# A change to a kernel

A Trainium2 kernel in Tile. Each change is traced through the code before it is run; then its result is given, and at the end why.

## The inputs

From the reference program:

~~~python
D_MODEL = 1024
BATCH = 1
SEQ = 1024
DEPTH = 1
DEC_BATCH = 8
DEC_SEQ = 4
PAST_LEN = 4096
PAGE_SIZE = 128
GDN_HEADS = 8
GDN_DK = 64
GDN_DV = 64
GDN_CONV = 4
GDN_CHUNK = 64
GDN_QK_DIM = GDN_HEADS * GDN_DK
GDN_V_DIM = GDN_HEADS * GDN_DV
GDN_CONV_DIM = 2 * GDN_QK_DIM + GDN_V_DIM
MLA_HEADS = 8
MLA_NOPE = 64
MLA_ROPE = 32
MLA_V = 64
MLA_KV_RANK = 128
MLA_Q_DIM = MLA_HEADS * (MLA_NOPE + MLA_ROPE)
ROPE_THETA = 10000.0
ATTN_Q_BLOCK = 128
MIX_WIDTH = GDN_V_DIM + MLA_HEADS * MLA_V
IN_SPLITS = (GDN_CONV_DIM, GDN_V_DIM, GDN_HEADS, GDN_HEADS, MLA_Q_DIM, MLA_KV_RANK, MLA_ROPE)
IN_DIM = sum(IN_SPLITS)
D_FF = 2816
N_MOD = 9
NORM_EPS = 1e-6
kernel_name = "hybrid_gdn_mla_macaron_adaln_step"
~~~

The reference program's inputs, by name, type and shape:

~~~text
x_prompt: float32 [1, 1024, 1024]
x_sample: float32 [8, 4, 1024]
cache_ckv: float32 [1, 320, 128, 128]
cache_krope: float32 [1, 320, 128, 32]
state_conv: float32 [1, 8, 3, 1536]
state_gdn: float32 [1, 8, 8, 64, 64]
page_table: int32 [8, 32]
c_prompt: float32 [1, 1024]
c_sample: float32 [8, 1024]
ada_w: float32 [1, 1024, 9216]
ada_b: float32 [1, 9216]
norm_ffn1: float32 [1, 1024]
ffn1_wi: float32 [1, 1024, 5632]
ffn1_wo: float32 [1, 2816, 1024]
norm_mix: float32 [1, 1024]
w_in: float32 [1, 1024, 2992]
gdn_conv_w: float32 [1, 4, 1536]
gdn_a_log: float32 [1, 8]
gdn_dt_bias: float32 [1, 8]
gdn_norm: float32 [1, 64]
mla_qn_norm: float32 [1, 64]
mla_qr_norm: float32 [1, 32]
mla_ckv_norm: float32 [1, 128]
mla_kr_norm: float32 [1, 32]
mla_kn_norm: float32 [1, 64]
mla_w_uk: float32 [1, 128, 8, 64]
mla_w_uv: float32 [1, 128, 8, 64]
w_out: float32 [1, 1024, 1024]
norm_ffn2: float32 [1, 1024]
ffn2_wi: float32 [1, 1024, 5632]
ffn2_wo: float32 [1, 2816, 1024]
~~~

## The kernel

This version passes the check below. Parts that the changes do not touch are left out, as marked.

~~~python
from contextlib import ExitStack
import numpy as np
import concourse.bass as bass
import concourse.tile as tile
from concourse import mybir
F32 = mybir.dt.float32
F32R = mybir.dt.float32r
I32 = mybir.dt.int32
AF = mybir.ActivationFunctionType
ALU = mybir.AluOpType
AX = mybir.AxisListType
PSUM = bass.MemoryType.PSUM
DRAM = bass.MemoryType.DRAM
P = 128
D = 1024
KT = D // P
NP = 1024
NSEQ = 8
NQ = 4
NS = NSEQ * NQ
NT = NP + NS
NB = 3
BW = NT // NB
NTL = 9
NMOD = 9
NROW = 1 + NSEQ
EPS = 1e-6
# ... lines 28 to 38 stand in the diff
class Banks:
    def __init__(self, **pools):
        self.pools = pools
    def tile(self, shape, dtype, tag, name):
        return self.pools[tag].tile(shape, dtype, tag=tag, name=name)
class Kernel:
    def __init__(self, tc, ins, outs, dbg=None):
        self.tc, self.nc, self.i, self.o = tc, tc.nc, ins, outs
# ... lines 47 to 50 left out
    def pool(self, name, **kw):
        return self.ctx.enter_context(self.tc.tile_pool(reuse_waits="tile", name=name, **kw))
    def split(self, raw, shape, lo_eng=None):
# ... lines 54 to 56 left out
        nc.scalar.copy(hi, raw)
# ... lines 58 to 61 left out
    def load_cols(self, w, c0, n):
        raw = self.wraw.tile([P, KT, P], F32, tag="wraw", name="wraw")
        self.nc.sync.dma_start(out=raw[:, :, :n], in_=w[:, c0:c0 + n].rearrange("(k p) c -> p k c", p=P))
        return raw
    def load_rows(self, w, r0):
        raw = self.wraw.tile([P, D], F32, tag="wraw", name="wraw")
        self.nc.sync.dma_start(out=raw, in_=w[r0:r0 + P, :])
        return raw
    def mm3(self, out, whi, wlo, ahi, alo, first, last):
# ... lines 71 to 73 left out
        nc.tensor.matmul(out, wlo, ahi, start=False, stop=last)
# ... lines 75 to 86 left out
    def weights(self):
        e = ExitStack()
        self.wraw = e.enter_context(self.tc.tile_pool(reuse_waits="tile", name="wraw", bufs=3))
        self.wsp = e.enter_context(self.tc.tile_pool(reuse_waits="tile", name="wsp", bufs=1))
        return e
    def residents(self):
        e = ExitStack()
        xp = e.enter_context(self.tc.tile_pool(reuse_waits="tile", name="xp", bufs=1, side="right"))
# ... lines 95 to 97 left out
        return tp.tile(shape, F32, tag="r", name=name, bufs=self.rbufs)
    def segs(self, c0, n):
        out, at = [], c0
        while at < c0 + n:
            b = at // BW
            m = min((b + 1) * BW, c0 + n) - at
            out.append((b, at - b * BW, m, at - c0))
# ... lines 105 to 152 left out
    def ada(self, m0, nm, tp, ps, tag, bufs=0):
# ... lines 154 to 156 left out
        for j in range(2 * nm):
            c0 = m0 * D + j * 512
            for kp in range(4):
                raw = (tp.tile([P, 2, 512], F32, tag="adaw", name="adaw", bufs=bufs) if bufs
                       else self.wraw.tile([P, 2, 512], F32, tag="wraw", name="adaw"))
                nc.sync.dma_start(out=raw, in_=w[kp * 256:(kp + 1) * 256, c0:c0 + 512].rearrange("(k p) c -> p k c", p=P))
# ... lines 163 to 168 left out
        nc.scalar.copy(row[:np_], acc[:np_])
# ... lines 170 to 173 left out
        for j in range(2 * nm):
            m, k0 = m0 + j // 2, (j % 2) * 4
            nc.vector.tensor_tensor(out=self.modT[:, m, k0:k0 + 4, :], in0=pt[:, :, j, 0:NROW],
                                    in1=bias[:, m, k0:k0 + 4].unsqueeze(2).to_broadcast([P, 4, NROW]), op=ALU.add)
        for m in range(m0, m0 + nm):
# ... lines 179 to 188 left out
    def norm(self, mscale, mshift, tp, ps, between=None):
        nc = self.nc
        W = BW // 4
        ss = ps.tile([P, 512], F32, tag="C", name="ss")
# ... lines 193 to 211 left out
        for b in range(NB):
            x = self.xb[b]
            rb = ps.tile([P, 512], F32, tag="B" if b == 2 else "C", name="rb")
# ... lines 215 to 219 left out
            if n < BW:
# ... lines 221 to 226 left out
                nc.scalar.copy(hi[:, :, n:], t)
                nc.vector.tensor_tensor(out=lo[:, :, n:], in0=t, in1=f(hi[:, :, n:]), op=ALU.subtract)
            for k in range(KT):
# ... lines 230 to 233 left out
                if k in LOP:
                    nc.scalar.activation(t[:, :n], t[:, :n], AF.Identity, bias=sh)
                    nc.scalar.copy(hi[:, k, :n], t[:, :n])
# ... lines 237 to 241 left out
    def residual(self, b, d, m, ps, tp):
        nc = self.nc
        x = self.xb[b]
        n = BW if b < NB - 1 else BW - NS
        nc.vector.scalar_tensor_tensor(out=x[:, d, :n], in0=ps[:, :n], scalar=self.modT[:, m, d, 0:1], in1=x[:, d, :n],
                                       op0=ALU.mult, op1=ALU.add)
        if n < BW:
            t = tp.tile([P, NS], F32, tag="rt", name="rt", bufs=2)
# ... lines 250 to 256 stand in the diff
        def up(ff):
            gw = self.split(self.load_cols(wi, ff * P, P), (KT, P))
            uw = self.split(self.load_cols(wi, F + ff * P, P), (KT, P))
            res = []
            for b in range(NB):
                pg = ps.tile([P, 2, 512], F32, tag="A", name="pg")
                for g, (whi, wlo) in enumerate((gw, uw)):
                    for k in range(KT):
                        self.mm3(pg[:, g, :BW], whi[:, k, :], wlo[:, k, :], self.hhi[b][:, k, :], self.hlo[b][:, k, :], k == 0, k == KT - 1)
                    if g == 0:
                        hook(3.5)
                s = tp.tile([P, BW], F32, tag="fs", name="fs", bufs=2)
                nc.scalar.activation(s, pg[:, 0, :BW], AF.Silu)
                a = tp.tile([P, BW], F32, tag="fa", name="fa", bufs=2)
                nc.vector.tensor_tensor(out=a, in0=s, in1=pg[:, 1, :BW], op=ALU.mult)
                hl = tp.tile([P, 2, BW], F32R, tag="a", name="ahl", bufs=8)
                nc.scalar.copy(hl[:, 0], a)
                nc.vector.tensor_tensor(out=hl[:, 1], in0=a, in1=f(hl[:, 0]), op=ALU.subtract)
# ... lines 275 to 281 stand in the diff
                    po = ps.tile([P, 512], F32, tag="B", name="po")
                    for n, (ff, act) in enumerate(chunk):
                        self.mm3(po[:, :BW], ws[n][0][:, d * P:(d + 1) * P], ws[n][1][:, d * P:(d + 1) * P],
# ... lines 285 to 291 stand in the diff
        for c in chunks:
            cur = []
            for n, ff in enumerate(c):
                cur.append((ff, up(ff)))
# ... lines 296 to 305 stand in the diff
                for k in range(4):
                    nc.tensor.transpose(pt[:n, k, :], self.xb[b][:, 4 * g + k, cb:cb + n], self.ident)
                nc.vector.tensor_copy(yt[:n, 512 * g:512 * g + 512], pt[:n].rearrange("p a b -> p (a b)"))
            for r, m, p, t0 in parts:
                nc.sync.dma_start(out=self.rows_of(self.o["y_prompt"], self.o["y_sample"], p, t0, m), in_=yt[r:r + m])
    def key_tables(self, tp, ps, tag):
        nc, i = self.nc, self.i
# ... lines 313 to 331 left out
    def split_small(self, src, name, tmp, pool):
        nc = self.nc
        raw = tmp([P, 512], "sraw")
# ... lines 335 to 343 left out
    def proj_weights(self, eng=None):
# ... lines 345 to 347 left out
        m = sum(n for _, n in pieces)
        raw = self.wraw.tile([P, KT, P], F32, tag="wraw", name="wraw")
        at = 0
        for c0, n in pieces:
            nc.sync.dma_start(out=raw[:, :, at:at + n], in_=w[:, c0:c0 + n].rearrange("(k p) c -> p k c", p=P))
# ... lines 353 to 355 left out
        nc.scalar.copy(hi[:, :, :m], raw[:, :, :m])
        (eng or nc.gpsimd).tensor_tensor(out=lo[:, :, :m], in0=raw[:, :, :m], in1=f(hi[:, :, :m]), op=ALU.subtract)
        return hi, lo, m
    def proj(self, evac, ps, post=None):
        self.waiting.append((evac, post))
# ... lines 361 to 363 left out
        while self.worder and len(self.wready) < 3:
            self.wready.append(self.proj_weights())
        for b in range(NB):
            for (evac, post), (hi, lo, m) in zip(self.waiting, self.wready):
# ... lines 368 to 371 left out
                if b == NB - 1 and post is not None:
                    (self.active if n == 1 else self.held).append(post)
                if n == 1:
                    self.hook()
        del self.wready[:n]
        self.waiting = []
    def hook(self):
        done = object()
        for g in list(self.active):
            if next(g, done) is done:
                self.active.remove(g)
    def to_row(self, row):
        def evac(b, pp, m):
            self.nc.scalar.copy(row[:m, b * BW:(b + 1) * BW], pp[:m, :BW])
        return evac
    def to_tokens(self, row, m, ps, sink):
        nc = self.nc
        for t0, n, sz in ((0, 4, P), (4, 4, P), (8, 1, NS)):
            pt = ps.tile([P, 4, P], F32, tag="B", name="ptk")
            for t in range(n):
                c0 = (t0 + t) * P
                nc.tensor.transpose(pt[:sz, t, :m], row[:m, c0:c0 + sz], self.ident[:m, :m])
            sink(t0, n, sz, pt)
    def rsqrt(self, y, v, t):
        nc = self.nc
        nc.vector.tensor_scalar(y.bitcast(I32), v.bitcast(I32), -0.5, float(0x5f3759df), ALU.mult, ALU.add)
        for _ in range(3):
# ... lines 399 to 401 left out
    def pow_rs(self, out, ss, n, scale, tp, post=None, bufs=2):
# ... lines 403 to 412 left out
    def mixer_consts(self, mp, tp, ps):
# ... lines 414 to 418 left out
        self.convw = mp.tile([P, 4, 12], F32, name="convw")
        nc.vector.tensor_copy(self.convw, pt[:, 0, 0:48].rearrange("p (j m) -> p j m", m=12))
        st = tp.tile([24, 1536], F32, tag="stc", name="stc")
        nc.scalar.dma_start(out=st, in_=i["state_conv"][0].rearrange("s j c -> (s j) c"))
        self.stT = mp.tile([P, 12, 24], F32, name="stT")
        pt = ps.tile([P, 512], F32, tag="B", name="pt")
        for m in range(12):
# ... lines 426 to 431 stand in the diff
            setattr(self, nm, t)
        self.cpsel = mp.tile([P, 2, P], F32, name="cpsel")
        nc.vector.memset(self.cpsel, 0.0)
        for cp in range(2):
            nc.vector.memset(self.cpsel[cp * 64:cp * 64 + 64, cp, :], 1.0)
        self.g_q = mp.tile([P, 96], F32, name="g_q")
        for n, nm, d in ((0, "mla_qn_norm", 64), (64, "mla_qr_norm", 32)):
            nc.scalar.dma_start(out=self.g_q[:, n:n + d], in_=i[nm][0].rearrange("(o n) -> o n", o=1).to_broadcast([P, d]))
        self.g_ckv = self.bcast_load(mp, i["mla_ckv_norm"][0], P, "g_ckv")
        self.g_kr = self.bcast_load(mp, i["mla_kr_norm"][0], 32, "g_kr")
        self.g_kn = self.bcast_load(mp, i["mla_kn_norm"][0], 64, "g_kn")
        self.g_alog = self.bcast_load(mp, i["gdn_a_log"][0], H, "g_alog")
        self.g_dt = self.bcast_load(mp, i["gdn_dt_bias"][0], H, "g_dt")
    def gates(self, row, mp, tp, ps):
        nc = self.nc
        tb = mp.tile([P, NTL, 48], F32, name="tb")
# ... lines 448 to 453 left out
        sh = [P, NTL, H]
        new = lambda name: mp.tile(sh, F32, name=name)
# ... lines 456 to 478 left out
        al = mp.tile([P, H], F32, name="al")
# ... lines 480 to 488 left out
        self.gc = mp.tile([P, 8, H], F32, name="gc")
# ... lines 490 to 492 left out
        self.egc = mp.tile([P, 8, H], F32, name="egc")
# ... lines 494 to 496 left out
        self.ekd = mp.tile([P, 8, H], F32, name="ekd")
        nc.scalar.activation(self.ekd.rearrange("p t h -> p (t h)"), kd, AF.Exp)
        self.begc = mp.tile([P, 8, H], F32, name="begc")
        nc.vector.tensor_tensor(out=self.begc, in0=self.egc, in1=self.beta[:, 0:8, :], op=ALU.mult)
        self.eglS = mp.tile([P, 8, 2, 4], F32, name="eglS")
# ... lines 502 to 505 left out
        pb = ps.tile([P, 512], F32, tag="B", name="pb")
        bt = self.beta[:, 0:8, :].rearrange("p t h -> p (t h)")
        for cp in range(2):
            q = slice(cp * 64, cp * 64 + 64)
            nc.tensor.matmul(pb[q, 0:64], bt[q, :], self.ident[q, q], start=True, stop=True)
        nc.vector.tensor_copy(self.bi, pb[:, 0:64])
        nc.vector.tensor_copy(self.betaK, self.beta[:, 0:8, :])
        self.alpha = mp.tile([NS, H], F32, name="alpha")
# ... lines 514 to 516 left out
    def decay(self, m, mp, tp, ps):
# ... lines 518 to 542 left out
    def conv(self, m, tp, ps, post):
        nc = self.nc
        W = NP + 3 + 7 * NSEQ
        raw = self.r(tp, [P, W], "raw")
        sraw = raw[:, NP + 3:].rearrange("p (s r) -> p s r", r=7)
        def evac(b, pp, mm):
            n = BW if b < NB - 1 else BW - NS
            nc.scalar.copy(raw[:, 3 + b * BW:3 + b * BW + n], pp[:, :n])
            if n < BW:
                nc.scalar.copy(sraw[:, :, 3:7], pp[:, n:BW].rearrange("p (s q) -> p s q", q=NQ))
        self.proj(evac, ps, post(raw))
    def taps(self, m, raw, tp):
# ... lines 555 to 562 stand in the diff
        n = W - 3
        nc.scalar.activation(y[:, :n], raw[:, 0:n], AF.Copy, scale=self.convw[:, 0, m:m + 1])
        for j in range(1, 4):
            nc.vector.scalar_tensor_tensor(out=y[:, :n], in0=raw[:, j:j + n], scalar=self.convw[:, j, m:m + 1], in1=y[:, :n],
                                           op0=ALU.mult, op1=ALU.add)
        nc.scalar.activation(raw[:, :NP], y[:, :NP], AF.Silu)
        nc.scalar.activation(raw[:, NP:NT].rearrange("p (s q) -> p s q", q=NQ), y[:, NP + 3:W].rearrange("p (s r) -> p s r", r=7)[:, :, 0:4], AF.Silu)
        return raw, y
    def tok_l2(self, yt, post, tp, ps):
        nc = self.nc
        tok = self.r(tp, [P, NTL, 2, 64], "tok")
        ss = tp.tile([P, NTL * 2], F32, tag="tss", name="tss", bufs=2)
        nc.gpsimd.memset(ss[:, 16:18], 1.0)
        def sink(t0, n, sz, pt):
# ... lines 577 to 580 left out
            nc.scalar.copy(tok[:sz, t0:t0 + n].rearrange("p t r d -> p t (r d)"), pv)
        self.to_tokens(yt, P, ps, sink)
        rs = tp.tile([P, NTL * 2], F32, tag="trs", name="trs", bufs=2)
        self.pow_rs(rs, ss, NTL * 2, 1.0, tp, post)
# ... lines 585 to 594 left out
    def channels(self, tok, ps, out):
        nc = self.nc
        for g in range(2):
# ... lines 598 to 600 left out
            nc.scalar.copy(out[:, 512 * g:512 * (g + 1)], pt)
    def pair_products(self, lT, rT, dm, ps):
        nc = self.nc
        for r in range(2):
            pk = ps.tile([P, 8, 64], F32, tag="B", name="pk")
            q = slice(r * 64, r * 64 + 64)
            for t in range(8):
                for cp in range(2):
                    c0 = t * P + cp * 64
                    nc.tensor.matmul(pk[cp * 64:cp * 64 + 64, t, :], lT[q, c0:c0 + 64], rT[q, c0:c0 + 64], start=True, stop=True)
# ... lines 611 to 616 left out
    def dram(self):
        dp = self.pool("dram", bufs=1, space=DRAM)
# ... lines 619 to 622 left out
        self.qr_d = t("qr_d", [NTL, P, 768])
        self.v_d = t("v_d", [8, P, 512])
        self.a_d = t("a_d", [P, 8, H, 64])
        self.t_d = t("t_d", [P, 2, 32, 32])
        self.tn_d = t("tn_d", [P, 32, 32])
        self.smp_d = t("smp_d", [3, NQ, NSEQ, 512])
        self.smps_d = t("smps_d", [2, NQ, NSEQ, H])
        self.smpo_d = t("smpo_d", [NQ, NSEQ, 512])
        self.z_d = t("z_d", [4, P, NT])
# ... lines 632 to 646 stand in the diff
        dm = self.load_dm(m, tp)
# ... lines 648 to 663 stand in the diff
        self.nc.sync.dma_start(out=kT, in_=self.kT_d[m])
        dm = self.load_dm(m, tp)
        yield
        self.channels(qd, ps, yt)
        self.nc.sync.dma_start(out=self.qd_d[m], in_=yt[:, :NP])
        yield
        self.to_dram(self.qk_d, m, self.pair_products(kT, qT, dm, ps))
    def load_dm(self, m, tp):
        dm = self.r(tp, [P, 8, 2, 64], "dml")
        self.nc.sync.dma_start(out=dm.rearrange("p t r i -> p (t r i)"), in_=self.dm_d[m])
        return dm
# ... lines 675 to 681 stand in the diff
                for r in range(2):
                    nc.vector.tensor_tensor(out=tok[:, t0:t0 + n, r, :], in0=pt[:, 0:n, r * 64:r * 64 + 64],
                                            in1=self.beta[:, t0:t0 + n, 2 * m + r].unsqueeze(2).to_broadcast([P, n, 64]), op=ALU.mult)
            else:
                nc.vector.tensor_copy(tok[:sz, 8].rearrange("p r d -> p (r d)"), pt[:sz, 0, :])
        self.to_tokens(yt, P, ps, sink)
        self.to_dram(self.vb_d, m, tok[:, 0:8])
        self.smp_out(2, m, tok)
    def invert(self, tp, rp):
        nc = self.nc
        M = tp.tile([P, 2, 32, 32], F32, name="M")
        low = self.r(rp, [P, 32, 32], "low")
        nc.sync.dma_start(out=low.rearrange("p a b -> p (a b)"), in_=self.i["k_low"].to_broadcast([P, 1024]))
        for b in range(2):
            for cp in range(2):
                r = cp * 64 + b * 32
                with nc.allow_non_contiguous_dma(reason="rows of 32 words"):
                    nc.sync.dma_start(out=M[cp * 64:cp * 64 + 64, b], in_=self.a_d[r:r + 32, :, :, b * 32:b * 32 + 32].rearrange("j t h i -> (t h) j i"))
        yield
        nc.gpsimd.tensor_tensor(out=M, in0=M, in1=self.bi.rearrange("p (b i) -> p b i", b=2).unsqueeze(2).to_broadcast([P, 2, 32, 32]), op=ALU.mult)
        yield
        yield
        for b in range(2):
            nc.gpsimd.memset(M[:, b].rearrange("p c i -> p (c i)")[:, 0::33], 1.0)
        for j in range(31):
            n, w = 31 - j, j + 1
            sh = [P, 2, n, w]
            t = tp.tile([P, 2 * n * w], F32, tag="inv", name="inv", bufs=1)
            tv = t.rearrange("p (b i c) -> p b i c", b=2, c=w)
            nc.vector.tensor_tensor(out=tv, in0=M[:, :, j, 0:w].unsqueeze(2).to_broadcast(sh), in1=M[:, :, j, j + 1:].unsqueeze(3).to_broadcast(sh), op=ALU.mult)
            nc.vector.tensor_tensor(out=M[:, :, j + 1:, 0:w], in0=M[:, :, j + 1:, 0:w], in1=tv, op=ALU.subtract)
            yield
        for b in range(2):
            X = self.r(rp, [P, 32, 32], "X")
            nc.gpsimd.tensor_tensor(out=X, in0=M[:, b].rearrange("p i c -> p c i"), in1=low.rearrange("p i c -> p c i"), op=ALU.mult)
            nc.sync.dma_start(out=self.t_d[:, b], in_=X)
            yield
        X = self.r(rp, [P, 32, 32], "X")
        nc.gpsimd.tensor_tensor(out=X, in0=M[:, 0], in1=low, op=ALU.mult)
        nc.sync.dma_start(out=self.tn_d, in_=X)
        yield
    def rope(self, r, n, out, tp, t0=0):
# ... lines 724 to 754 left out
        self.proj(self.to_row(row), ps, self.mla_q_post(m, row, tp, ps))
    def mla_q_post(self, m, row, tp, ps):
        nc = self.nc
        yield
        tok = self.r(tp, [P, NTL, P], "mqt")
        def sink(t0, n, sz, pt):
            nc.scalar.copy(tok[:sz, t0:t0 + n, :], pt[:sz, 0:n, :])
# ... lines 762 to 767 stand in the diff
        q = self.r(rp, [P, 1, H, 96], "mq")
        if sz < P:
            nc.vector.memset(q, 0.0)
        qf = q.rearrange("p t h d -> p (t h d)")
        nc.sync.dma_start(out=qf[:sz], in_=self.qr_d[t, :sz])
        sq = self.r(rp, [P, H, 96], "mqs")
        nc.scalar.activation(sq, q[:, 0], AF.Square)
        ss = tp.tile([P, 3, 2, H], F32, tag="hs2", name="hs2", bufs=2)
        for n, (d0, d1) in enumerate(((0, 64), (64, 96))):
            nc.vector.tensor_reduce(out=ss[:, 0, n], in_=sq[:, :, d0:d1], axis=AX.X, op=ALU.add)
            nc.vector.tensor_scalar(ss[:, 0, n], ss[:, 0, n], 1.0 / (d1 - d0), EPS, ALU.mult, ALU.add)
        yield
        self.rsqrt(*(ss[:, n].rearrange("p a h -> p (a h)") for n in (1, 0, 2)))
        for n, (d0, d1) in enumerate(((0, 64), (64, 96))):
            nc.vector.tensor_tensor(out=q[:, 0, :, d0:d1], in0=q[:, 0, :, d0:d1], in1=ss[:, 1, n].unsqueeze(2).to_broadcast([P, H, d1 - d0]), op=ALU.mult)
        nc.gpsimd.tensor_tensor(out=q[:, 0], in0=q[:, 0], in1=self.g_q.unsqueeze(1).to_broadcast([P, H, 96]), op=ALU.mult)
        yield
        self.rope(q[:, :, :, 64:96], H, q[:, :, :, 64:96], tp, t)
        if sz == P:
            nc.sync.dma_start(out=self.qc_d[t], in_=qf)
        else:
            nc.gpsimd.tensor_copy(self.qs, q[:NS, 0])
        yield
    def mla_c(self, tp, mp, ps, rp):
        nc, o = self.nc, self.o
        row = self.r(rp, [P, NT], "ckr")
        self.proj(self.to_row(row), ps, self.mla_c_post(row, tp, mp, ps, rp))
    def mla_c_post(self, row, tp, mp, ps, rp):
        nc, o = self.nc, self.o
        yield
        c = self.r(rp, [P, NTL, 1, P], "ctok")
        nc.vector.memset(c[:, 8], 0.0)
        def sink(t0, n, sz, pt):
            nc.scalar.copy(c[:sz, t0:t0 + n, 0, :], pt[:sz, 0:n, :])
# ... lines 802 to 810 left out
        for t0, n, sz in ((0, 4, P), (4, 4, P), (8, 1, NS)):
# ... lines 812 to 815 left out
            nc.scalar.copy(self.cTh[:, t0 * P:t0 * P + w], pt[:, :w])
            nc.vector.tensor_tensor(out=self.cTl[:, t0 * P:t0 * P + w], in0=pt[:, :w], in1=f(self.cTh[:, t0 * P:t0 * P + w]), op=ALU.subtract)
            if t0 == 8:
                nc.scalar.copy(self.csT, pt[:, :NS])
# ... lines 820 to 822 left out
        self.kr = mp.tile([P, NTL, 1, 32], F32, name="kr")
# ... lines 824 to 828 left out
        for t in range(NTL):
# ... lines 830 to 841 left out
            if sz < P:
                nc.gpsimd.tensor_copy(self.rsn, rs[:NS])
                continue
# ... lines 845 to 847 left out
            nc.scalar.copy(v, pv)
# ... lines 849 to 852 left out
            nc.gpsimd.tensor_copy(kc[:, :, 64:96], self.kr[:, t, :, :].to_broadcast([P, H, 32]))
            nc.sync.dma_start(out=self.kc_d[t], in_=kc.rearrange("p h d -> p (h d)"))
    def proj_z(self, m, tp, ps):
        nc = self.nc
        zt = self.r(tp, [P, NT], "zt")
        self.proj(lambda b, pp, mm: nc.scalar.activation(zt[:, b * BW:(b + 1) * BW], pp[:, :BW], AF.Silu), ps)
        nc.sync.dma_start(out=self.z_d[m], in_=zt)
# ... lines 860 to 865 stand in the diff
        while len(self.wready) < 3:
            self.wready.append(self.proj_weights(WENG and self.nc.vector))
    def mixer_in(self):
        nc, tc = self.nc, self.tc
        order = ORDER.split()
        c = self.keep
        self.eglK = c.tile([P, 17, 4], F32, name="eglK")
        self.bi = c.tile([P, 64], F32, name="bi")
        self.betaK = c.tile([P, 8, H], F32, name="betaK")
        self.qs = c.tile([NS, H, 96], F32, name="qs")
        self.cs = c.tile([NS, P], F32, name="cs")
# ... lines 877 to 883 stand in the diff
                if t[0] == "k":
                    self.conv(4 + m, tp, ps, lambda raw: self.gdn_k(m, raw, tp, ps))
                elif t[0] == "q":
                    self.conv(m, tp, ps, lambda raw: self.gdn_q(m, raw, tp, ps))
                elif t[0] == "v":
                    self.conv(8 + m, tp, ps, lambda raw: self.gdn_v(m, raw, tp, ps))
                elif t[0] == "c":
                    self.mla_c(ml, mp, ps, tp)
                elif t[0] == "m":
                    self.mla_q(m, tp, ps)
# ... lines 894 to 902 stand in the diff
                start(order.pop(0), None)
                start(order.pop(0), None)
                self.mixer_consts(mp, t0, ps)
                self.active.append(self.in_turn([self.gates(row, mp, t0, ps)] + [self.decay(m, mp, tp, ps) for m in range(2)]))
                while order[0][0] == "m":
                    start(order.pop(0), None)
                while self.active:
                    self.hook()
            self.active = [self.in_turn([self.decay(m, mp, tp, ps) for m in range(2, 4)])] + self.held
            with tc.tile_pool(reuse_waits="tile", name="ml", bufs=1) as ml:
                self.wuv = self.split_small(self.i["mla_w_uv"][0].rearrange("r h d -> r (h d)"), "wuv", lambda s, nm: self.r(tp, s, nm), ml)
                for t in order:
# ... lines 915 to 918 left out
                        self.conv(m, tp, ps, lambda raw: self.gdn_q(m, raw, tp, ps))
                    elif t[0] == "v":
                        self.conv(8 + m, tp, ps, lambda raw: self.gdn_v(m, raw, tp, ps))
                    elif t[0] == "c":
                        self.mla_c(ml, mp, ps, tp)
                    elif t[0] == "m":
                        self.mla_q(m, tp, ps)
# ... lines 926 to 936 stand in the diff
                    self.hook()
                for g in range(3):
                    pt = ps.tile([P, 4, P], F32, tag="B", name="pnc")
                    for m in range(4):
                        nc.tensor.transpose(pt[:27, m, :], self.ncv[:, 4 * g + m, :], self.ident)
                    nv = self.r(tp, [27, 512], "ncvo")
                    nc.vector.tensor_copy(nv, pt[:27].rearrange("p m c -> p (m c)"))
# ... lines 944 to 949 stand in the diff
    def mix_tiles(self):
        self.mix = [self.hp.tile([P, KT, BW], F32, tag=f"hi{b}", name=f"mix{b}") for b in range(NB)]
    def mix_at(self, k, rows, c0, n):
        return [(self.mix[b][rows, k, cb:cb + m], off, m) for b, cb, m, off in self.segs(c0, n)]
    def mix_split(self, b, tp):
        nc = self.nc
        m = self.mix[b]
# ... lines 957 to 961 left out
        for k in range(0, KT, 2):
            nc.scalar.copy(hi[:, k:k + 2], m[:, k:k + 2])
            nc.vector.tensor_tensor(out=lo[:, k:k + 2], in0=m[:, k:k + 2], in1=f(hi[:, k:k + 2]), op=ALU.subtract)
        return hi, lo
    def gdn_out(self, o, sz, c0, tp, ps, tag):
# ... lines 967 to 981 left out
        nc.sync.dma_start(out=zt[:, :, :sz], in_=self.z_d[:, :, c0:c0 + sz].rearrange("m p c -> p m c"))
        for v, off, n in self.mix_at(slice(0, 4), slice(0, P), c0, sz):
            nc.vector.scalar_tensor_tensor(out=v, in0=pt[:, :, off:off + n], scalar=self.g_gdn, in1=zt[:, :, off:off + n], op0=ALU.mult, op1=ALU.mult)
    def scan_gen(self, tp, ps, tag):
        nc = self.nc
        S = tp.tile([P, 4, 64], F32, tag="S", name="S0", bufs=2)
# ... lines 988 to 990 left out
        def prep(T):
# ... lines 992 to 995 left out
            us = tp.tile([P, H, 32], F32, tag="sU", name="sU", bufs=1)
# ... lines 997 to 1006 left out
            for cp in range(2):
# ... lines 1008 to 1011 left out
                nc.vector.scalar_tensor_tensor(out=us[r1], in0=pU[r1], scalar=-1.0, in1=self.betaK[r1, T, :].unsqueeze(2).to_broadcast([32, H, 32]), op0=ALU.mult, op1=ALU.mult)
                for h in range(H):
                    nc.tensor.matmul(pV[r0, h, :], us[r1, h, :], tt[r1, h, 32:64], start=True, stop=True)
                nc.scalar.copy(tt[r0, :, 32:64], pV[r0])
# ... lines 1016 to 1021 left out
            for cp in range(2):
# ... lines 1023 to 1025 left out
                nc.scalar.copy(d["w"][:, cp], pw)
# ... lines 1027 to 1030 left out
            for cp in range(2):
                for hp in range(2):
# ... lines 1033 to 1035 left out
                    nc.scalar.copy(st[s][half(cp)], pu[half(cp)].rearrange("p (q r) d -> p q r d", r=2)[:, :, hp, :])
# ... lines 1037 to 1039 left out
        for s in range(17):
# ... lines 1041 to 1053 left out
            last = S
            S = tp.tile([P, 4, 64], F32, tag="S", name="S", bufs=2)
            srows = allp or half(act[0][0])
            if not allp:
                other = half(1 - act[0][0])
                nc.vector.tensor_copy(S[other], last[other])
            nc.vector.tensor_tensor(out=S[srows], in0=last[srows], in1=self.eglK[srows, s, :].unsqueeze(2).to_broadcast([srows.stop - srows.start, 4, 64]), op=ALU.mult)
# ... lines 1061 to 1068 left out
            for hp, n in act:
                d, cp = ds[n // 2], n % 2
                for q in range(4):
                    nc.tensor.matmul(po[half(cp), q, :], d["qd"][half(hp), q, cp * 64:cp * 64 + 64], last[half(hp), q, :], start=True, stop=True)
            for hp, n in act:
                nc.scalar.copy(ds[n // 2]["o"][half(n % 2), :, hp, :], po[half(n % 2)])
# ... lines 1075 to 1090 left out
    def gdn_sample(self, tp, ps, tag):
# ... lines 1092 to 1110 left out
        def sums(out):
            n = 32
            while n > 1:
# ... lines 1114 to 1118 left out
        for t in range(NQ):
# ... lines 1120 to 1125 left out
            yield from sums(vp)
# ... lines 1127 to 1135 left out
            yield from sums(o[:, t, :])
# ... lines 1137 to 1144 left out
    def mla_prompt_gen(self, tp, ps):
# ... lines 1146 to 1156 left out
        for r in range(2):
            for g in range(2):
                cs = slice(512 * g, 512 * g + 512)
                nc.scalar.copy(qk[r]["khi"][96:104, cs], one[96:104])
                nc.scalar.copy(qk[r]["klo"][96:104, cs], zero[96:104])
# ... lines 1162 to 1164 left out
        def prep(h):
# ... lines 1166 to 1174 left out
            for n in ("q", "k"):
                hi, lo = T[n + "hi"], T[n + "lo"]
                for g in range(2):
# ... lines 1178 to 1181 left out
                    nc.scalar.copy(hi[:96, cs], pt[:96])
# ... lines 1183 to 1185 left out
            for qi in range(8):
                qc = slice(qi * P, qi * P + P)
                for c in range(0, qi + 1, 4):
# ... lines 1189 to 1196 left out
                    if qi == 5 and c == 0:
                        nc.scalar.copy(vhi[:, :, o], v)
# ... lines 1199 to 1203 left out
            for g in range(2):
# ... lines 1205 to 1208 left out
                nc.scalar.copy(T["qhi"][96:104, cs], t[96:104])
                nc.vector.tensor_tensor(out=T["qlo"][96:104, cs], in0=t[96:104], in1=f(T["qhi"][96:104, cs]), op=ALU.subtract)
            yield
        late, done, pas = [], [], {}
        def pv(h, qc, k, off, hi, lo):
            vhi, vlo = va[h % 2]
            if k == 0:
                pas[h, qc] = ps.tile([P, 512], F32, tag="V", name="pa")
            last = k == ORDER[qc][-1]
            self.mm3(pas[h, qc][:, off:], vhi[:, k], vlo[:, k], hi[:, off:], lo[:, off:], k == 0, last)
            if last:
                raw = tp.tile([P, 512], F32, tag="rc", name="rc", bufs=2)
                nc.scalar.copy(raw, pas.pop((h, qc)))
                done.append([2, h, qc, raw])
        def finish(h, qc, raw):
# ... lines 1224 to 1229 left out
            pb = ps.tile([P, 512], F32, tag="B", name="pb")
            for t in range(4):
                nc.tensor.matmul(pb[rows, t * P:t * P + P], rl[:, t:t + 1].to_broadcast([P, 64]), self.ident, start=True, stop=True)
            for v, o, n in self.mix_at(4 + h // 2, rows, qc * 512, 512):
                nc.vector.tensor_tensor(out=v, in0=pb[rows, o:o + n], in1=raw[rows, o:o + n], op=ALU.mult)
        def behind(lag):
            if len(late) > lag:
                pv(*late.pop(0))
            for d in list(done):
                d[0] -= 1
                if d[0] < 0:
                    finish(*d[1:])
                    done.remove(d)
        ORDER = ((0, 3, 2, 1), (0, 7, 6, 5, 1, 2, 3, 4))
        def products(h):
            T = qk[h % 2]
            for qc in range(2):
                for k in ORDER[qc]:
# ... lines 1248 to 1258 left out
                    nc.scalar.copy(hi[:, off:], pf[:, off:])
                    nc.gpsimd.tensor_tensor(out=lo[:, off:], in0=pf[:, off:], in1=f(hi[:, off:]), op=ALU.subtract)
                    late.append((h, qc, k, off, hi, lo))
                    behind(2)
                    yield
        for _ in prep(0):
            yield
        for h in range(H):
            nxt = prep(h + 1) if h + 1 < H else iter(())
            for _ in products(h):
                for _ in range(2):
                    next(nxt, None)
                yield
            for _ in nxt:
                yield
        while late or done:
            behind(0)
            yield
    def sample_gen(self, tp, ps):
# ... lines 1278 to 1280 left out
        B = lambda shape, name: ps.tile(shape, F32, tag="B", name=name)
# ... lines 1282 to 1288 left out
        def fetch():
# ... lines 1290 to 1292 left out
            if c % 2 == 0:
                krs.append(T([P, 16, 32], "krh", tag="krh", bufs=3))
            pieces.append(T([P, 8 * P], "ck", tag="ck", bufs=NBUF))
# ... lines 1296 to 1310 left out
        for g in range(2):
            pt = B([P, 512], "pwk")
            for h in range(4):
                c0 = (4 * g + h) * 64
                nc.tensor.transpose(pt[:64, h * P:(h + 1) * P], wuk[:, c0:c0 + 64], self.ident)
            nc.vector.tensor_copy(wukT[:, 4 * g:4 * g + 4, :], pt[:64].rearrange("p (h r) -> p h r", h=4))
            yield
        pa = B([P, H, NSEQ, NQ], "pqa")
        for h in range(H):
            nc.tensor.matmul(pa[:, h].rearrange("p s q -> p (s q)"), wukT[:, h, :], qsT[0:64, h, :], start=True, stop=True)
        qah, qal = (tp.tile([P, NSEQ, H, NQ], F32R, name=n) for n in ("qah", "qal"))
        qabs = T([P, NSEQ, H, NQ], "qabs", tag="sc", bufs=1)
        nc.vector.tensor_copy(qabs, pa.rearrange("p h s q -> p s h q"))
# ... lines 1324 to 1366 left out
        for _ in range(NBUF):
# ... lines 1368 to 1371 left out
        def half(s, g, pS, ss):
# ... lines 1373 to 1377 left out
            nc.scalar.copy(rx.rearrange("p j (a q) -> p (j a) q", q=NQ), rs.unsqueeze(2).to_broadcast([P, P, NQ]))
# ... lines 1379 to 1383 left out
            nc.scalar.copy(kT, pK)
# ... lines 1385 to 1391 left out
            nc.scalar.copy(sc, pR)
# ... lines 1393 to 1398 left out
            if g == 1:
                yield from soft(s)
        def soft(s):
# ... lines 1402 to 1410 left out
            for g in range(2):
# ... lines 1412 to 1414 left out
                nc.scalar.copy(pr[:, g].rearrange("p j m a -> p (j m a)"), pt)
# ... lines 1416 to 1424 left out
            for _ in range(4):
# ... lines 1426 to 1431 left out
        prev = None
        for n in range(8 * NSEQ + 1):
            cur = None
            if n < 8 * NSEQ:
                while len(pieces) <= n // 4 * 2 + 1:
# ... lines 1437 to 1444 left out
                nc.scalar.copy(hi, pt)
# ... lines 1446 to 1449 left out
            if prev is not None:
                pn, phi, plo = prev
# ... lines 1452 to 1468 left out
                if m == 3:
                    beside.append(half(s, g, pS, ss))
            prev = cur
        while beside:
# ... lines 1473 to 1525 left out
    def together(self, gens, filler):
        gens = [[0.0, *g] for g in gens]
        fill = [0.0, *filler]
        while gens:
            for g in [fill] + gens:
                g[0] += g[2]
                while g[0] >= 1:
# ... lines 1533 to 1536 left out
    def mixer_heads(self):
        nc, tc, i = self.nc, self.tc, self.i
        self.mix_tiles()
        with tc.tile_pool(reuse_waits="tile", name="mc", bufs=1) as mc:
# ... lines 1541 to 1554 left out
            with tc.tile_pool(reuse_waits="tile", name="sq", bufs=1, side="right") as sq, tc.tile_pool(reuse_waits="tile", name="psq", bufs=PSQ, space=PSUM) as pq:
                smp = self.sample_gen(sq, pq)
                with tc.tile_pool(reuse_waits="tile", name="mpp", bufs=1) as mp, tc.tile_pool(reuse_waits="tile", name="psm", bufs=1, space=PSUM) as ps:
                    with tc.manual_schedule(engines={mybir.EngineType.Pool}):
                        self.together([(self.mla_prompt_gen(mp, ps), 1)], (smp, RATIO[0]))
                with tc.tile_pool(reuse_waits="tile", name="sc", bufs=1) as sp, tc.tile_pool(reuse_waits="tile", name="pss", bufs=7 - PSQ, space=PSUM) as ps:
                    with tc.manual_schedule(engines={mybir.EngineType.Pool}):
                        self.together([(self.scan_gen(sp, ps, "S"), 1), (self.gdn_sample(sp, ps, "S"), RATIO[2])], (smp, RATIO[1]))
                    for _ in smp:
                        pass
    def mixer_out(self, tp, ps, after):
        wo = self.i["w_out"][0]
# ... lines 1567 to 1572 left out
        load = lambda d: self.split(self.load_cols(wo, d * P, P), (KT, P))
# ... lines 1574 to 1581 left out
        after()
def _consts():
# ... lines 1584 to 1595 left out
    d["k_rope"] = e(np.concatenate([np.cos(ang), np.sin(ang)], 1).reshape(NTL, P, 32).transpose(1, 0, 2))
    return d
def body(tc, ins, outs):
    k = Kernel(tc, ins, outs)
    nc = tc.nc
    with k.ctx:
        k.setup()
        k.dram()
        def run(gen):
            for _ in gen:
                pass
        with k.weights():
            with k.residents():
                with tc.tile_pool(reuse_waits="tile", name="ps1", bufs=2, space=PSUM) as ps, \
                        tc.tile_pool(reuse_waits="tile", name="tn", bufs=1, side="right") as tn:
                    with tc.tile_pool(reuse_waits="tile", name="t0", bufs=1) as tp:
                        def modulation():
                            k.key_tables(tp, ps, "C")
                            run(k.ada(0, 2, tp, ps, "C", 7))
                        k.load_x(ps, "C")
                        k.small_vectors(tp, ps, "C")
                        k.norm(1, 0, tn, ps, modulation)
                    with tc.tile_pool(reuse_waits="tile", name="t1", bufs=1) as tp, tc.tile_pool(reuse_waits="tile", name="tk", bufs=1) as tk:
                        def background():
                            yield from k.ada(2, 1, tk, ps, "C")
                            for m in (3, 5, 7):
                                yield from k.ada(m, 2, tk, ps, "C")
                        bg, credit = background(), [0.0]
                        def hook(us):
                            credit[0] += us
                            while credit[0] > 0:
                                next(bg, None)
                                credit[0] -= 1.85
                        def after():
                            run(bg)
# ... lines 1631 to 1637 stand in the diff
        k.mixer_heads()
        with k.weights(), k.residents():
            for b in range(NB):
# ... lines 1641 to 1647 stand in the diff
        "norm_ffn2", "ffn2_wi", "ffn2_wo"]
_OUTS = {"y_prompt": (1, NP, D), "y_sample": (NSEQ, NQ, D), "new_ckv_prompt": (1, 1, NP, P), "new_krope_prompt": (1, 1, NP, 32),
         "new_conv_prompt": (1, 1, 3, 1536), "new_gdn_prompt": (1, 1, H, 64, 64), "new_ckv_sample": (1, NSEQ, NQ, P),
         "new_krope_sample": (1, NSEQ, NQ, 32), "new_conv_sample": (1, NSEQ, 3, 1536), "new_gdn_sample": (1, NSEQ, H, 64, 64)}
def kernel(**inputs):
    import concourse.bacc as bacc
    from concourse.bass_utils import run_bass_kernel_spmd
    nc = bacc.Bacc("TRN2", target_bir_lowering=False, num_devices=1)
    arrays, ins, outs = {}, {}, {}
    given = {n: np.ascontiguousarray(inputs[n]) for n in _INS}
    given.update(_consts())
    for n, a in given.items():
        arrays[n] = a
        ins[n] = nc.dram_tensor(n, a.shape, mybir.dt.from_np(a.dtype), kind="ExternalInput").ap()
    for n, shape in _OUTS.items():
        outs[n] = nc.dram_tensor(n, shape, F32, kind="ExternalOutput").ap()
    with tile.TileContext(nc) as tc:
        body(tc, ins, outs)
    r = run_bass_kernel_spmd(nc, [arrays], core_ids=[0])
    return tuple(r.results[0][n] for n in _OUTS)
~~~

## The check

Each version is built for the chip and then run in the instruction-level simulator with its race detector on. The run must end, and the outputs must be finite and agree with the reference within bounds. A version can fail by a data race, a semaphore race, a deadlock, NaN or inf, wrong values, a read of memory that it has not written, or a refusal by the build. The simulator fills memory that was never written with NaN and refuses most reads of bytes that still belong to an earlier tile. Tile gives a tile its slot at its first write; tiles of one tag take their slots in the order in which the code first writes them, while other ready work may be reordered; a deadlock over slots is found when the kernel is built. The race detector takes semaphore waits and drains, with what follows from them, as order. Queue order serves between TensorE's matmuls and transposes, except in the row-tile case below; on another engine it does not order a compute instruction's write after an earlier compute instruction's read, whatever the distance. It also counts as data races, when nothing orders them, two engines on one PSUM bank and 32-partition quadrant, reads included; two matmuls from different row tiles of one tiling mode into one bank and quadrant; and two Pool instructions in which different Q7 cores both read or both write the same 16 partitions, the cores being counted from each operand's start partition. A wait on an engine's compute instruction covers its earlier compute instructions. Most reads of SBUF or PSUM bytes last written under another tensor's name are refused, padding included.

## Change 1, to the kernel above

~~~diff
--- before.py
+++ after.py
@@ -28,11 +28,12 @@
 H = 8
 PAST = 4096
 CH = 2
-ORDER = "k0 k1 m0 m1 m2 k2 k3 c0 I0 m3 m4 m5 F0 q0 q1 q2 q3 v0 v1 v2 v3 z0 z1 z2 z3"
+ORDER = "k0 k1 m0 m1 k2 k3 c0 m2 I0 m3 m4 m5 F0 q0 q1 q2 q3 v0 v1 v2 v3 z0 z1 z2 z3"
 PSQ = 3
 ADDP = 2
 WENG = 0
 LOP = (1, 3, 5, 7)
+LAG = (1, 2, 1)
 RATIO = (1.2, 6.0, 1.2)
 def f(ap):
     return ap.bitcast(F32)
@@ -250,7 +251,7 @@
             nc.vector.tensor_tensor(out=t.rearrange("p (s q) -> p s q", q=NQ), in0=ps[:, n:BW].rearrange("p (s q) -> p s q", q=NQ),
                                     in1=self.modT[:, m, d, 1:].unsqueeze(2).to_broadcast([P, NSEQ, NQ]), op=ALU.mult)
             nc.vector.tensor_tensor(out=x[:, d, n:], in0=x[:, d, n:], in1=t, op=ALU.add)
-    def ffn(self, wi, wo, mgate, tp, ps, after, hook=lambda us: None):
+    def ffn(self, wi, wo, mgate, tp, ps, hook=lambda us: None, after=None, each=None):
         nc = self.nc
         nf = wo.shape[0] // P
         F = wo.shape[0]
@@ -275,7 +276,7 @@
                 res.append(hl)
                 hook(3.5)
             return res
-        def down(chunk, after=None):
+        def down(chunk, last=False):
             ws = [self.split(self.load_rows(wo, ff * P), (D,)) for ff, _ in chunk]
             for b in range(NB):
                 for d in range(KT):
@@ -285,7 +286,9 @@
                                  act[b][:, 0], act[b][:, 1], n == 0, n == len(chunk) - 1)
                     self.residual(b, d, mgate, po, tp)
                     hook(0.45 * len(chunk))
-            if after:
+                if last and each:
+                    each(b)
+            if last and after:
                 after()
         chunks = [list(range(c, min(c + CH, nf))) for c in range(0, nf, CH)]
         prev = None
@@ -296,10 +299,12 @@
                 if n == 0 and prev is not None:
                     down(prev)
             prev = cur
-        down(prev, after)
-    def store_y(self, tp, ps, tag):
+        down(prev, True)
+    def store_y(self, ps, tag, block):
         nc = self.nc
         for b, cb, n, parts in self.tok_tiles():
+            if b != block:
+                continue
             yt = self.wraw.tile([P, D], F32, tag="wraw", name="yt")
             for g in range(2):
                 pt = ps.tile([P, 4, P], F32, tag=tag, name="pt")
@@ -426,6 +431,8 @@
             nc.tensor.transpose(pt[:, m * 24:(m + 1) * 24], st[:, m * P:(m + 1) * P], self.ident[:24, :24])
         nc.vector.tensor_copy(self.stT, pt[:, 0:288].rearrange("p (m r) -> p m r", r=24))
         self.ncv = mp.tile([P, 12, 27], F32, name="ncv")
+        self.zero3 = mp.tile([P, 3], F32, name="zero3")
+        nc.vector.memset(self.zero3, 0.0)
         for nm, shape in (("k_lcum", [P, P]), ("k_ball", [P, P]), ("k_lm", [P, 64]), ("k_rope", [P, NTL, 32])):
             t = mp.tile(shape, F32, name=nm)
             nc.scalar.dma_start(out=t, in_=i[nm])
@@ -555,8 +562,8 @@
         nc = self.nc
         W = NP + 3 + 7 * NSEQ
         sraw = raw[:, NP + 3:].rearrange("p (s r) -> p s r", r=7)
-        nc.gpsimd.memset(raw[:, 0:3], 0.0)
-        nc.gpsimd.tensor_copy(sraw[:, :, 0:3], self.stT[:, m, :].rearrange("p (s j) -> p s j", j=3))
+        nc.scalar.copy(raw[:, 0:3], self.zero3)
+        nc.scalar.copy(sraw[:, :, 0:3], self.stT[:, m, :].rearrange("p (s j) -> p s j", j=3))
         nc.gpsimd.tensor_copy(self.ncv[:, m, 0:3], raw[:, NP:NP + 3])
         nc.gpsimd.tensor_copy(self.ncv[:, m, 3:27].rearrange("p (s j) -> p s j", j=3), sraw[:, :, 4:7])
         y = self.r(tp, [P, NTL * P], "cy")
@@ -632,15 +639,15 @@
         self.qc_d, self.kc_d = (t(n, [8, P, 768]) for n in ("qc_d", "kc_d"))
     def gdn_k(self, m, raw, tp, ps):
         yt, y = self.taps(4 + m, raw, tp)
-        yield
+        yield from self.wait(LAG[0])
         l2 = self.tok_l2(yt, None, tp, ps)
         tok = next(l2)
-        yield
+        yield from self.wait(LAG[1])
         next(l2, None)
         self.to_dram(self.kbe_d, m, self.scaled(tok, self.begc, m, y))
         self.to_dram(self.kd_d, m, self.scaled(tok, self.ekd, m, yt))
         self.smp_out(1, m, tok)
-        yield
+        yield from self.wait(LAG[2])
         kT = self.r(tp, [P, NP], "kT")
         self.channels(tok, ps, kT)
         self.nc.sync.dma_start(out=self.kT_d[m], in_=kT)
@@ -648,16 +655,17 @@
         yield
         a = self.pair_products(kT, kT, dm, ps)
         self.nc.sync.dma_start(out=self.a_d[:, :, 2 * m:2 * m + 2, :], in_=a)
+        self.done["k"] += 1
     def gdn_q(self, m, raw, tp, ps):
         yt, y = self.taps(m, raw, tp)
-        yield
+        yield from self.wait(LAG[0])
         l2 = self.tok_l2(yt, 64 ** -0.5, tp, ps)
         tok = next(l2)
-        yield
+        yield from self.wait(LAG[1])
         next(l2, None)
         self.smp_out(0, m, tok)
         qd = self.scaled(tok, self.egc, m, y)
-        yield
+        yield from self.wait(LAG[2])
         qT = self.r(tp, [P, NP], "qT")
         self.channels(tok, ps, qT)
         kT = self.r(tp, [P, NP], "kT")
@@ -675,7 +683,7 @@
     def gdn_v(self, m, raw, tp, ps):
         nc = self.nc
         yt, y = self.taps(8 + m, raw, tp)
-        yield
+        yield from self.wait(LAG[0])
         tok = y.rearrange("p (t r d) -> p t r d", r=2, d=64)
         def sink(t0, n, sz, pt):
             if t0 < 8:
@@ -762,6 +770,7 @@
         self.to_tokens(row, P, ps, sink)
         nc.sync.dma_start(out=self.qr_d[0:8, :, m * P:(m + 1) * P].rearrange("t p c -> p t c"), in_=tok[:, 0:8])
         nc.sync.dma_start(out=self.qr_d[8, :NS, m * P:(m + 1) * P], in_=tok[:NS, 8])
+        self.done["m"] += 1
     def mla_q_finish(self, t, rp, tp):
         nc = self.nc
         sz = P if t < 8 else NS
@@ -860,6 +869,7 @@
     def mixer_start(self):
         self.rbufs = 9
         self.wready, self.active, self.held = [], [], []
+        self.done = {"k": 0, "m": 0}
         self.waiting, self.together_n = [], 3
         first = {"k": 512, "q": 0, "v": 1024, "c": 2832, "m": 2064, "z": 1536}
         self.worder = [[(2048, 16), (2960, 32)]] + [[(first[t[0]] + int(t[1]) * P, P)] for t in ORDER.split() if t[0] in first]
@@ -877,7 +887,7 @@
         self.krs = c.tile([NS, 32], F32, name="krs")
         self.csT = c.tile([P, NS], F32, name="csT")
         self.rsn = c.tile([NS, H], F32, name="rsn")
-        with tc.tile_pool(reuse_waits="tile", name="pswb", bufs=4, space=PSUM) as pb, tc.tile_pool(reuse_waits="tile", name="pswa", bufs=4, space=PSUM) as pa, tc.tile_pool(reuse_waits="tile", name="mw", bufs=1) as mp, tc.tile_pool(reuse_waits="tile", name="tw", bufs=1) as tp:
+        with tc.tile_pool(reuse_waits="tile", name="pswa", bufs=4, space=PSUM) as pa, tc.tile_pool(reuse_waits="tile", name="pswb", bufs=4, space=PSUM) as pb, tc.tile_pool(reuse_waits="tile", name="mw", bufs=1) as mp, tc.tile_pool(reuse_waits="tile", name="tw", bufs=1) as tp:
             ps = Banks(A=pa, B=pb)
             def start(t, ml):
                 m = int(t[1])
@@ -894,9 +904,9 @@
                 elif t[0] == "z":
                     self.proj_z(m, tp, ps)
                 elif t[0] == "I":
-                    self.active.append(self.invert(ml, tp))
+                    self.active.append(self.once("k", 4, self.invert(ml, tp)))
                 elif t[0] == "F":
-                    self.active.append(self.in_turn([self.mla_q_finish(t, tp, ml) for t in range(NTL)]))
+                    self.active.append(self.once("m", 6, self.in_turn([self.mla_q_finish(t, tp, ml) for t in range(NTL)])))
             with tc.tile_pool(reuse_waits="tile", name="tw0", bufs=1) as t0:
                 row = self.r(tp, [P, NT], "bakr")
                 self.proj(self.to_row(row), ps)
@@ -926,11 +936,11 @@
                     elif t[0] == "z":
                         self.proj_z(m, tp, ps)
                     elif t[0] == "I":
-                        self.active.append(self.invert(ml, tp))
+                        self.active.append(self.once("k", 4, self.invert(ml, tp)))
                     elif t[0] == "S":
                         self.active.append(self.gdn_sample(tp))
                     elif t[0] == "F":
-                        self.active.append(self.in_turn([self.mla_q_finish(t, tp, ml) for t in range(NTL)]))
+                        self.active.append(self.once("m", 6, self.in_turn([self.mla_q_finish(t, tp, ml) for t in range(NTL)])))
                 nc.vector.tensor_copy(self.eglK[0:64, 0:16, :], self.eglS[0:64].rearrange("p t c q -> p (t c) q"))
                 nc.vector.tensor_copy(self.eglK[64:P, 1:17, :], self.eglS[64:P].rearrange("p t c q -> p (t c) q"))
                 while self.active:
@@ -944,6 +954,13 @@
                     cs = slice(512 * g, 512 * g + 512)
                     nc.sync.dma_start(out=self.o["new_conv_prompt"][0, 0][:, cs], in_=nv[0:3])
                     nc.sync.dma_start(out=self.o["new_conv_sample"][0].rearrange("s j c -> (s j) c")[:, cs], in_=nv[3:27])
+    def wait(self, n):
+        for _ in range(n):
+            yield
+    def once(self, what, n, gen):
+        while self.done[what] < n:
+            yield
+        yield from gen
     def in_turn(self, gens):
         for g in gens:
             yield from g
@@ -1631,7 +1648,7 @@
                             k.norm(4, 3, tn, ps, k.mixer_start)
                             for b in range(NB):
                                 nc.sync.dma_start(out=k.x_d[b], in_=k.xb[b].rearrange("p k t -> p (k t)"))
-                        k.ffn(ins["ffn1_wi"][0], ins["ffn1_wo"][0], 2, tp, ps, after, hook)
+                        k.ffn(ins["ffn1_wi"][0], ins["ffn1_wo"][0], 2, tp, ps, hook, after)
             k.keep = k.ctx.enter_context(tc.tile_pool(reuse_waits="tile", name="keep", bufs=1, side="right"))
             with tc.manual_schedule(engines={mybir.EngineType.Pool}):
                 k.mixer_in()
@@ -1641,7 +1658,7 @@
                 nc.sync.dma_start(out=k.xb[b].rearrange("p k t -> p (k t)"), in_=k.x_d[b])
             with tc.tile_pool(reuse_waits="tile", name="ps2", bufs=2, space=PSUM) as ps, tc.tile_pool(reuse_waits="tile", name="t2", bufs=1) as tp:
                 k.mixer_out(tp, ps, lambda: k.norm(7, 6, tp, ps))
-                k.ffn(ins["ffn2_wi"][0], ins["ffn2_wo"][0], 8, tp, ps, lambda: k.store_y(tp, ps, "C"))
+                k.ffn(ins["ffn2_wi"][0], ins["ffn2_wo"][0], 8, tp, ps, each=lambda b: k.store_y(ps, "C", b))
 _INS = ["x_prompt", "x_sample", "cache_ckv", "cache_krope", "state_conv", "state_gdn", "page_table", "c_prompt", "c_sample",
         "ada_w", "ada_b", "norm_ffn1", "ffn1_wi", "ffn1_wo", "norm_mix", "w_in", "gdn_conv_w", "gdn_a_log", "gdn_dt_bias", "gdn_norm",
         "mla_qn_norm", "mla_qr_norm", "mla_ckv_norm", "mla_kr_norm", "mla_kn_norm", "mla_w_uk", "mla_w_uv", "w_out",
~~~

### Trace

1. The hunks in order.
- `ORDER` moves m2 behind c0; `LAG = (1, 2, 1)` is new.
- `ffn` takes `hook, after, each`; `down` takes `last`, calls `each(b)` after each block of the last chunk and `after()` at the end.
- `store_y(ps, tag, block)` skips other blocks; it uses tag `wraw` and PSUM tag "C".
- `zero3` [P, 3] in `mp`, zeroed on VectorE.
- `taps`: two Pool writes of `raw` become ScalarE copies.
- `gdn_k`, `gdn_q`, `gdn_v`: yields become `wait(LAG[..])`, one hook later in k and q.
- `done` counters; `once` gates `invert` on 4 k's and the q finish on 6 m's.
- `pswa` and `pswb` swap order.
- The two `ffn` calls follow the signature.

2. ORDER against weights. `worder` and `order` are both made from `ORDER`, so each `wready` entry meets its own projection. "bakr", k0 and k1 are still the first three. The loop `while order[0][0] == "m"` now starts m0 and m1 and stops at k2. No trip is lost, since the later loop handles "m" (`elif t[0] == "m"`).

3. Who writes `zero3` before its read? `self.proj(evac, ps, post(raw))` only creates the generator; `taps` runs at its first `next`. k0 and k1 have n = 3 and go to `held`, which joins `active` after the tw0 block. `mixer_consts` is called before that and contains `nc.vector.memset(self.zero3, 0.0)`. The tile lies in `mp`, which spans the whole phase. A [P, 3] fp32 SBUF source is legal for a ScalarE copy.

4. `taps` values. `raw[:, 0:3]` gets zeros, and `sraw[:, :, 0:3]` gets [P, 8, 3] from `stT` viewed as (s j). The evacuation fills 3..1026 and `sraw[:, :, 3:7]`, so every column read by `raw[:, j:j + n]` is written. The next ScalarE instruction reads columns just written by ScalarE, which the queue alone does not make safe. These are ordinary tile accesses, whose read-after-write is tracked and given waits, as for the ScalarE evacuation of the same tile. The Pool reads into `ncv` precede the Silu write of `raw` and are tracked likewise.

5. DRAM order. Does `load_dm` reach `dm_d[2]` before `decay(2)` writes it? Count hooks from k2's first: k2's generator starts at hook 3. Its nexts are 1 taps, 2 first l2 part, 3 empty, 4 second part, 5 channels and `load_dm`, so `load_dm` falls at hook 7, against 6 before. Decay sits earlier in `active` and begins at hook 1 as before. m2 formerly ran inside tw0, so it never lent decay a hook here. The distance only grows. k3 loads at hook 10, against 9.

6. `a_d` and `qr_d`. k3 starts at its own b2; next 6 falls on m2's b1, where `done["k"]` becomes 4. `I0` comes after m2, so `invert` starts at m3's b0, after all four `a_d` stores. `done["m"]` rises after both `qr_d` stores of each m; the six are m0 to m5. The sixth rises at q0's b0, and F, later in the list, begins in that hook. `while self.active` cannot spin for ever, since both counts are met by generators that are active by then.

7. Slots of tag "r", 9 of them. Does the extra lag jam them? Early phase: raw0, raw1, raw2, y0, y1 at hook 1; tok0, tok1 at hook 2; y2 at hook 3; raw3 at hook 4 is the ninth. At hook 4 the second l2 part and `scaled` release raw0, y0, raw1 and y1, with outputs placed in `y` and `yt`. Decay's tiles stand in lines left out; one held over would make raw3 wait. The release of raw0 needs no newer "r" tile in the printed lines, so a wait there need not be a cycle. Pool is held to program order here, so a Pool instruction on a newer decay tile could stand in front; the printed lines do not show one.

8. The q phase is tighter. At q2's b0: `low`, raw0, y0, tok0, raw1, y1 live (6), then raw2 (7), mq (8), mqs (9). mqs is freed by the Square and the reductions (8). qT makes 9; `channels` frees tok0 (8); kT makes 9; `dml` is the tenth and waits. What can free a slot without a later "r" tile? q0's next 6, `self.channels(qd, ps, yt)`, reads y0 into yt and stores it: transposes, a ScalarE copy and a DMA.
Does PSUM tag "B" let it through? q1's `tok_l2` stands between, and its three `ptk` tiles may hold three of four banks while tok1 waits behind `dml`. One bank remains, and the two `channels` tiles use it one after another. Then y0 and raw0 are free; `dml` and tok1 follow, making 9 with `low`, mq, qT, kT, raw1, y1, raw2.

9. q2's b2: the pair product may want a tile (part of it is in lines left out). It frees one; the product then frees qT, kT and dml. Would the next mq come too early? A finish takes 3 hooks, equal to one projection, so mq and mqs are always first written at a b0, never between `dml` and the product. After q3 the v generators need only raw and y, and `invert` reaches its X tiles around hook 35 from m3's b0, during z0 and z1. The chain is tight but closes.

10. `store_y` per block. The last `down` finishes all eight `d` of block b before `each(b)`; transposes read `self.xb[b][..., cb:cb + n]`, that block alone, and `residual` for later blocks touches other tiles. Every block 0 to 2 is called once, so every row is stored. `yt` uses the three `wraw` slots; the last chunk's weight loads and splits were issued earlier, so those slots return. "C" has two banks and each `pt` is copied out by VectorE at once. For ffn1, `hook, after` land positionally in the right parameters, and `after()` still runs once.

11. PSUM swap. Four banks each, eight in total, and `Banks(A=pa, B=pb)` still maps names. Reuse of ps1's banks is tracked by tile, so what changes is which tiles wait.

12. Weighing. No race or unwritten read is shown. The riskiest new access is `dml` in `gdn_q`, asking for a tenth "r" slot; `self.channels(qd, ps, yt)` closes it, since that frees two slots without a newer tile. The remaining risk is a slot deadlock through decay or the c0 body, whose lines are left out. The forecast is a pass.

Verdict before the run: it passes the check (chance of passing: 76 in 100).

### Result

The version passed the check.

## Why change 1 passed

A near version produced NaN or inf:

~~~text
NonfiniteError: a_d_80 has 16384 nan elements, 25%
~~~

From that version to this one (the hunks that bear on the fault; 2 others are left out):

~~~diff
--- before.py
+++ after.py
@@ -29,10 +29,10 @@
 PAST = 4096
 CH = 2
-ORDER = "k0 k1 m0 m1 m2 k2 k3 c0 I0 m3 m4 m5 F0 q0 q1 q2 q3 v0 v1 v2 v3 z0 z1 z2 z3"
+ORDER = "k0 k1 m0 m1 k2 k3 c0 m2 I0 m3 m4 m5 F0 q0 q1 q2 q3 v0 v1 v2 v3 z0 z1 z2 z3"
 PSQ = 3
 ADDP = 2
 WENG = 0
 LOP = (1, 3, 5, 7)
-LAG = (2, 2, 2)
+LAG = (1, 2, 1)
 RATIO = (1.2, 6.0, 1.2)
 def f(ap):
@@ -656,4 +656,5 @@
         a = self.pair_products(kT, kT, dm, ps)
         self.nc.sync.dma_start(out=self.a_d[:, :, 2 * m:2 * m + 2, :], in_=a)
+        self.done["k"] += 1
     def gdn_q(self, m, raw, tp, ps):
         yt, y = self.taps(m, raw, tp)
@@ -868,4 +870,5 @@
         self.rbufs = 9
         self.wready, self.active, self.held = [], [], []
+        self.done = {"k": 0, "m": 0}
         self.waiting, self.together_n = [], 3
         first = {"k": 512, "q": 0, "v": 1024, "c": 2832, "m": 2064, "z": 1536}
@@ -934,9 +937,9 @@
                         self.proj_z(m, tp, ps)
                     elif t[0] == "I":
-                        self.active.append(self.invert(ml, tp))
+                        self.active.append(self.once("k", 4, self.invert(ml, tp)))
                     elif t[0] == "S":
                         self.active.append(self.gdn_sample(tp))
                     elif t[0] == "F":
-                        self.active.append(self.in_turn([self.mla_q_finish(t, tp, ml) for t in range(NTL)]))
+                        self.active.append(self.once("m", 6, self.in_turn([self.mla_q_finish(t, tp, ml) for t in range(NTL)])))
                 nc.vector.tensor_copy(self.eglK[0:64, 0:16, :], self.eglS[0:64].rearrange("p t c q -> p (t c) q"))
                 nc.vector.tensor_copy(self.eglK[64:P, 1:17, :], self.eglS[64:P].rearrange("p t c q -> p (t c) q"))
@@ -955,4 +958,8 @@
         for _ in range(n):
             yield
+    def once(self, what, n, gen):
+        while self.done[what] < n:
+            yield
+        yield from gen
     def in_turn(self, gens):
         for g in gens:
~~~

The fragile place is the first step of `invert`, which loads M from `self.a_d`. Tile can order that load only after stores already written in the code, so all four `gdn_k` generators must have reached `out=self.a_d[:, :, 2 * m:2 * m + 2, :]` before it.

The near version shows the failure. One M load takes 32 x 8 x 8 x 32 = 65536 elements; 16384 NaN is 25%, exactly one head pair of four. Its `LAG = (2, 2, 2)` puts the product at a generator's 8th resumption. k2 begins at its own b2 and gets there at m3's b0, ahead of `invert` in `active`. k3 gets there only at m4's b0, while `invert` loads at m3's b0. The missing pair is therefore likely k3's; the message names none.

In this version the product is the 6th resumption, and m2 stands before I0, so k3 stores at m2's b1. `while self.done[what] < n:` then holds `invert` back until four stores are written, whatever the lag. Which of the three differences would suffice alone is not run. In the kernel before the change k3's product was the 5th resumption, at m3's b0, and only its earlier place in `active` protected it. This rule comes from the code and the checker's treatment of unwritten memory.

On a chip. No chip run of this version is shown, and a pass in the simulator leaves that open.

The trace in hindsight. The forecast was right. Step 6 decided it: `done["k"]` reaches 4 at m2's b1, before I0 is started. Recounting k3's resumptions, the nine "r" slots, and `invert` reaching its X tiles at hook 35 gives the same numbers. 

Step 12 ranked `dml` as riskiest, though the near version's fault lay at the load closed in step 6. The pass settles the slot doubts of steps 7 to 9 for the build. Step 3's n = 3, step 7's decay tiles and step 9's product tile rested on left-out lines.

To carry over. When a change delays or reorders generators that share a DRAM tensor, count each writer's resumptions against the reader's first one, or find a counter that holds the reader until every store has been written in the code.
